# A change to a kernel

A Trainium2 kernel in Tile for eight cores. Each change is traced through the code before it is run; then its result is given, and at the end why.

## The inputs

From the reference program:

~~~python
D_MODEL = 1024
BATCH = 1
SEQ = 1024
DEPTH = 1
D_MIX = D_MODEL
SC_WIDTH = D_MIX // 4
SC_GROUPS = 4
SC_KERNEL = 3
GDN_WIDTH = D_MIX // 2
GDN_HEADS = 4
GDN_HEAD_DIM = GDN_WIDTH // GDN_HEADS
GDN_CONV = 4
GDN_CHUNK = 64
SB_WIDTH = D_MIX - SC_WIDTH - GDN_WIDTH
SB_HEADS = 4
SB_HEAD_DIM = SB_WIDTH // SB_HEADS
SB_BLOCK = 128
D_FF = 256 * ((8 * D_MODEL // 3 + 255) // 256)
FFN_CONV = 3
NORM_EPS = 1e-6
SPLIT_SIZES = (SC_WIDTH, SC_WIDTH, SC_WIDTH,
               GDN_WIDTH, GDN_WIDTH, GDN_WIDTH, GDN_WIDTH, GDN_HEADS, GDN_HEADS,
               SB_WIDTH, SB_WIDTH, SB_WIDTH)
D_IN_PROJ = 3 * SC_WIDTH + 4 * GDN_WIDTH + 2 * GDN_HEADS + 3 * SB_WIDTH
kernel_name = 'hymba_style_conv_gdn_stickbreaking_hybrid'
_drawn_inputs = setup_float32
def setup_float32(seed: int = 0) -> dict:
    key = jax.random.key(0)
    ks = jax.random.split(key, 16)
    f32 = jnp.float32
    nrm = lambda k, shape: jax.random.normal(k, shape, f32)
    dt = jnp.exp(jax.random.uniform(ks[6], (DEPTH, GDN_HEADS), f32, np.log(1e-3), np.log(1e-1)))
    return {
        'x': nrm(ks[0], (BATCH, SEQ, D_MODEL)),
        'w_norm_mix': 1.0 + 0.02 * nrm(ks[1], (DEPTH, D_MODEL)),
        'w_mix_in': nrm(ks[2], (DEPTH, D_MODEL, D_IN_PROJ)) * D_MODEL ** -0.5,
        'w_sconv': nrm(ks[3], (DEPTH, SC_KERNEL, SC_WIDTH)) * SC_KERNEL ** -0.5,
        'w_gdn_conv': nrm(ks[4], (DEPTH, GDN_CONV, 3 * GDN_WIDTH)) * GDN_CONV ** -0.5,
        'gdn_a_log': jnp.log(jax.random.uniform(ks[5], (DEPTH, GDN_HEADS), f32, 1.0, 16.0)),
        'gdn_dt_bias': dt + jnp.log(-jnp.expm1(-dt)),
        'w_gdn_norm': 1.0 + 0.02 * nrm(ks[7], (DEPTH, GDN_HEAD_DIM)),
        'w_mix_out': nrm(ks[8], (DEPTH, D_MIX, D_MODEL)) * D_MIX ** -0.5,
        'w_norm_ffn': 1.0 + 0.02 * nrm(ks[9], (DEPTH, D_MODEL)),
        'w_ffn_up': nrm(ks[10], (DEPTH, D_MODEL, 2 * D_FF)) * D_MODEL ** -0.5,
        'w_ffn_conv': nrm(ks[11], (DEPTH, FFN_CONV, 2 * D_FF)) * FFN_CONV ** -0.5,
        'w_ffn_down': nrm(ks[12], (DEPTH, D_FF, D_MODEL)) * D_FF ** -0.5,
        'w_norm_final': 1.0 + 0.02 * nrm(ks[13], (D_MODEL,)),
    }
def setup_float32(seed=0):
    import zlib
    import numpy as np
    out = dict(_drawn_inputs(seed))
    spreads = {}
    factors = {'w_gdn_norm': 7.349, 'w_norm_ffn': 4.347, 'w_norm_final': 2.742}
    for name, (base, spread) in spreads.items():
        noise = np.random.default_rng([zlib.crc32(name.encode()), seed]).standard_normal(out[name].shape)
        drawn = base * np.exp(spread * noise) if base else spread * noise
        out[name] = __import__('jax').numpy.asarray(drawn.astype(out[name].dtype))
    for name, factor in factors.items():
        out[name] = (out[name] * factor).astype(out[name].dtype)
    return out
def setup_inputs():
    return {k: jnp.asarray(v).astype(jnp.bfloat16) for k, v in setup_float32(0).items()}
~~~

## The kernel

This version passes the check below. Parts that the changes do not touch are left out, as marked.

~~~python
import contextlib
import numpy as np
import ml_dtypes
import concourse.bass as bass
from concourse import mybir
from concourse.libnrt import (
    PhysicalAddress,
    get_dma_mask_from_physical,
    logical_to_physical_core_id,
)
BF = mybir.dt.bfloat16
F32 = mybir.dt.float32
ACTF = mybir.ActivationFunctionType
ALU = mybir.AluOpType
PSUM = bass.MemoryType.PSUM
POOL = mybir.EngineType.Pool
RG = [list(range(8))]
EPS = 1e-6
NEG = -1e30
def input_shard_spec():
    return {"w_ffn_down": (None, "hbm", None)}
def _phys(arm, rank):
    lg = arm.logical - arm.logical % 8 + rank
    return logical_to_physical_core_id(lg, arm.node_id_4, trn_type="TRN2")
def _route(arm, src, dst):
    ps, pd = _phys(arm, src), _phys(arm, dst)
    return PhysicalAddress.from_phys(pd), get_dma_mask_from_physical(ps, pd)
def _exchange(tc, stream, shared, plan, acquire):
    dests = [[d for d, _, _ in plan(r)] for r in range(8)]
    with tc.collective(
        replica_groups=RG, shared_outs=shared, sems=1, stream=stream
    ) as cc:
        (sem,) = cc.sems
        for arm in tc.SwitchCoreId([POOL], n=256):
            me = arm.logical % 8
            if not dests[me]:
                cc.wait_entry_barrier(synchronizes=shared)
            for dst, out_ap, in_ap in plan(me):
                pa, mask = _route(arm, me, dst)
                cc.remote_dma(
                    out_ap,
                    in_ap,
                    remote_sem=sem,
                    pid=pa.pnc,
                    routing_id=pa.rid,
                    dma_engine_mask=mask,
                )
            inc = sum(
                _route(arm, r, me)[1].bit_count()
                for r in range(8)
                for d in dests[r]
                if d == me
            )
            if inc:
                cc.wait_inc(sem, inc, acquire=acquire)
I32 = mybir.dt.int32
SYNC = mybir.DependencyClass.Sync
ORD = {mybir.EngineType.PE, mybir.EngineType.Activation, mybir.EngineType.DVE}
NOSYNC = mybir.DependencyClass.NoSync
def _tables():
    P = 128
    i = np.arange(P)
    ident = np.eye(P)
    ones = np.ones((P, P))
    tri = np.where(i[:, None] >= i[None, :], -1.0, 0.0)
    strict = np.where(i[:, None] > i[None, :], 1.0, 0.0)
    upinc = np.where(i[None, :] >= i[:, None], 1.0, 0.0)
    def blk(n):
        return np.where(i[:, None] // n == i[None, :] // n, 1.0, 0.0)
    b8 = strict * blk(8)
    lv = [strict * (blk(2 * n) - blk(n)) for n in (8, 16, 32, 64)]
    later = np.where(i[None, :] <= i[:, None], NEG, 0.0)
    bf = np.concatenate(
        [ident, -ident, later, -ones, tri, strict, upinc, -b8] + [-m for m in lv], axis=1
    )
    f32 = np.concatenate([ones, upinc], axis=1)
    core = np.zeros((8, P, 16))
    for c in range(8):
        p = c // 2
        core[c, :, 0:3] = np.where(np.arange(3) < p, 0.0, NEG)[None, :]
        core[c, :, 8] = 0.0 if p == 0 else 1.0
    return (
        bf.astype(ml_dtypes.bfloat16),
        f32.astype(np.float32),
        core.astype(np.float32),
    )
def kernel(tc, ins, outs):
    nc = tc.nc
    V, A, G, T, S = nc.vector, nc.scalar, nc.gpsimd, nc.tensor, nc.sync
    bf_np, f32_np, core_np = _tables()
    bf_d = nc.inline_tensor(bf_np, name="tab_bf")
    f32_d = nc.inline_tensor(f32_np, name="tab_f32")
    core_d = nc.inline_tensor(core_np, name="tab_core")
    pid = S.partition_id()
    own_row = S.snap(pid * 128)
    pair_row = S.snap((pid // 2) * 256)
    halo_row = S.snap(((pid // 2) * 256 + 1021) % 1024)
    s128 = S.snap((pid % 2) * 128)
    s256 = S.snap((pid % 2) * 256)
    s2 = S.snap((pid % 2) * 2)
    s1408 = S.snap((pid % 2) * 1408)
    x_d = ins["x"][0]
    win = ins["w_mix_in"][0].rearrange("(k p) c -> p k c", p=128)
    def dep(later, earlier, cls):
        tc.add_manual_dep(
            later.ins, earlier.ins.name, mybir.DependencyInfo(cls, mybir.DependencyReason.DATA), reason="order"
        )
    with contextlib.ExitStack() as st:
        cp = st.enter_context(tc.tile_pool(name="cp", bufs=1))
        wk2 = st.enter_context(tc.tile_pool(name="wk2", bufs=2))
        cur_pool = [cp]
        def sb(shape, dt, name, pool=None):
            return (pool or cur_pool[0]).tile(shape, dt, name=name)
        chm = tc.tile_pool(name="ch", bufs=1)
        ch = chm.__enter__()
        cur_pool[0] = ch
        e1m = tc.tile_pool(name="e1", bufs=1)
        e1 = e1m.__enter__()
        KV = sb([128, 3, 512], BF, "KV", cp)
        MB = sb([128, 3, 512], BF, "MB", cp)
        YB = sb([128, 8, 128], BF, "YB", cp)
        HB = sb([128, 2, 1024], BF, "HB", cp)
        HL = sb([128, 16], BF, "HL", cp)
        sqz = sb([128, 512], BF, "sqz")
        rowsA = sb([128, 3, 256], BF, "rowsA", e1)
        rowsS = sb([128, 128], BF, "rowsS", e1)
        rowsB = sb([128, 1408], BF, "rowsB", e1)
        sx = sb([128, 4], F32, "sx")
        mhalf = sb([128, 8], F32, "mhalf", cp)
        wz = sb([128, 512], BF, "wz", cp)
        tiny = sb([128, 8], F32, "tiny", cp)
        G.memset(tiny[:], 0.0)
        G.memset(mhalf[:], -0.5)
        V.memset(wz[:], 0.0)
        MB5 = MB[:].rearrange("p s (h c) -> p s h c", h=2)
        V.memset(sx[:], 1.0)
        V.memset(KV[:], 0.0)
        V.memset(HL[:], 0.0)
        V.memset(MB5[:, :, :, 128:256], 0.0)
        V.memset(sqz[:], 0.0)
        tb = sb([128, 12 * 128], BF, "tb", cp)
        tf = sb([128, 256], F32, "tf")
        tcore = sb([128, 16], F32, "tcore")
        xt = [sb([128, 1024], BF, f"xt{b}", e1) for b in range(2)]
        xh = sb([128, 1024], BF, "xh", e1)
        wmix = sb([128, 1024], BF, "wmix", e1)
        idt = sb([128, 128], BF, "idt", cp)
        alog = sb([128, 2], BF, "alog", e1)
        ea = sb([128, 2], F32, "ea")
        A.dma_start(out=wmix[:], in_=ins["w_norm_mix"][0:1, :].partition_broadcast(128))
        A.dma_start(out=idt[:], in_=bf_d[:, 0:128])
        S.dma_start(out=alog[:], in_=ins["gdn_a_log"][0:1, bass.ds(s2, 2)].partition_broadcast(128))
        for b in range(2):
            S.dma_start(out=xt[b][:], in_=x_d[bass.ds(pair_row + b * 128, 128), :])
        S.dma_start(out=xh[0:3, :], in_=x_d[bass.ds(halo_row, 3), :])
        S.dma_start(out=tcore[:], in_=core_d[bass.ds(pid, 1)].rearrange("a p f -> (a p) f"))
        gcv = ins["w_gdn_conv"][0].rearrange("k (j c) -> k j c", j=3)
        S.dma_start(out=rowsA[0:4], in_=gcv[:, :, bass.ds(s256, 256)])
        def wload(name, start, width, dyn):
            t = sb([128, 8, width], BF, "w_" + name, e1)
            S.dma_start(out=t[:], in_=win[:, :, bass.ds(dyn + start, width)])
            return t
        wg = sb([128, 8, 2, 2], BF, "wg", e1)
        wgd = win[:, :, 2816:2824].rearrange("p k (y h) -> p k y h", y=2)
        for y in range(2):
            S.dma_start(out=wg[:, :, y, :], in_=wgd[:, :, y, bass.ds(s2, 2)])
        w_k = wload("k", 1280, 256, s256)
        dtb = sb([128, 2], BF, "dtb", e1)
        S.dma_start(out=dtb[:], in_=ins["gdn_dt_bias"][0:1, bass.ds(s2, 2)].partition_broadcast(128))
        S.dma_start(out=tb[:], in_=bf_d[:, :])
        S.dma_start(out=tf[:], in_=f32_d[:, :])
        S.dma_start(out=rowsS[0:3, :], in_=ins["w_sconv"][0][:, bass.ds(s128, 128)])
        w_sk = wload("sk", 3080, 128, s128)
        w_sv = wload("sv", 3336, 128, s128)
# ... lines 175 to 178 left out
        w_sc = [wload(f"sc{j}", 256 * j, 128, s128) for j in range(3)]
        fc = ins["w_ffn_conv"][0]
        S.dma_start(out=rowsB[0:3, :], in_=fc[:, bass.ds(s1408, 1408)])
        S.dma_start(out=rowsB[3:6, :], in_=fc[:, bass.ds(s1408 + 2816, 1408)])
        wgn = sb([128, 128], BF, "wgn")
        S.dma_start(out=wgn[:], in_=ins["w_gdn_norm"][0:1, :].partition_broadcast(128))
        xo = sb([128, 1024], BF, "xo")
        S.dma_start(out=xo[:], in_=x_d[bass.ds(own_row, 128), :])
        wnf = sb([128, 1024], BF, "wnf", cp)
        wo = sb([128, 8, 1024], BF, "wo", cp)
        wup = [sb([128, 8, 2, 256], BF, f"wup{j}", cp) for j in range(3)]
        def load_after(gate, out, in_):
            d = S.dma_start(out=out, in_=in_)
            dep(d, gate, SYNC)
        wod = ins["w_mix_out"][0]
        wup_d = ins["w_ffn_up"][0].rearrange("(k p) c -> p k c", p=128)
        wdn_d = ins["w_ffn_down"][0].rearrange("(j p) c -> p j c", p=128)
        def load_wo(gate):
            for i, r0 in enumerate((0, 256, 384, 768, 128, 512, 640, 896)):
                load_after(gate, wo[:, i, :], wod[r0 : r0 + 128, :])
        def load_wup(gate, j):
            w = 256 if j < 5 else 128
            for gv in range(2):
                load_after(
                    gate, wup[j][:, :, gv, :], wup_d[:, :, bass.ds(s1408 + gv * 2816 + j * 256, w)]
                )
        tbl = [tb[:, 128 * i : 128 * i + 128] for i in range(12)]
        _, nident, mlater, nones, trin, mstrict, mupinc, mb8 = tbl[:8]
        ident = idt[:]
        mlv = tbl[8:12]
        onesf = tf[:, 0:128]
        utf = tf[:, 128:256]
        def bc4(ap, n=4):
            return ap.unsqueeze(1).broadcast_to([128, n, 128])
        V.tensor_copy(
            MB5[:, :, :, 0:128], ident.unsqueeze(1).unsqueeze(1).broadcast_to([128, 3, 2, 128])
        )
        def rstd(dst, ss, n, scale, eps=EPS, np_=128):
            tmp = wk2.tile([128, 8], F32, name="rtmp")
            V.tensor_scalar(tmp[0:np_, 0:n], ss, scale, eps, ALU.mult, ALU.add)
            G.tensor_tensor(dst, tmp[0:np_, 0:n], mhalf[0:np_, 0:n], ALU.pow)
        pm = tc.tile_pool(name="pm", bufs=1, space=PSUM)
        pmp = pm.__enter__()
        def ps(tag, dt=F32, n=512):
            bufs = {"pj": 2, "g": 4, "sb": 2}[tag]
            return pmp.tile([128, n], dt, name=tag, tag=tag, bufs=bufs)
        def halves(out, in_, first):
            e = (A.copy, V.tensor_copy) if first else (V.tensor_copy, A.copy)
            e[0](out[:, 0], in_[:, 0])
            e[1](out[:, 1], in_[:, 1])
        def warm(lhs, n):
            o = ps("pj")
            for _ in range(n):
                T.matmul(o[:], lhsT=lhs, rhs=wz[:], start=True, stop=True)
        hT = sb([128, 8, 260], BF, "hT", e1)
        scr = sb([128, 1024], BF, "scr", cp)
        xw = [sb([128, 1024], BF, f"xw{b}", e1) for b in range(2)] + [xh]
        dgr = [sb([128, 128], BF, f"dgr{b}", e1) for b in range(3)]
        rx = sb([128, 4], F32, "rx")
        order = tc.manual_schedule(engines=ORD)
        order.__enter__()
        warm(wz[:, 0:128], 24)
        A.activation(ea[:], alog[:], ACTF.Exp)
        A.activation(tiny[:, 4:5], tiny[:, 5:6], ACTF.Softplus)
        def spread(b, evs, tag):
            dst = hT[:, :, 4 + 128 * b : 132 + 128 * b]
            for n in range(2):
                tp = ps(tag)
                for k in range(4):
                    kk_ = 4 * n + k
                    T.matmul(
                        tp[:, k * 128 : (k + 1) * 128], lhsT=xw[b][:, kk_ * 128 : (kk_ + 1) * 128],
                        rhs=dgr[b][:], start=True, stop=True,
                    )
                evs[n](dst[:, 4 * n : 4 * n + 4, :], tp[:].rearrange("p (k t) -> p k t", k=4))
        A.activation(scr[:], xt[0][:], ACTF.Square, accum_out=sx[:, 0:1])
        V.tensor_tensor(xw[0][:], xt[0][:], wmix[:], ALU.mult)
        rstd(rx[:, 0:1], sx[:, 0:1], 1, 1.0 / 1024)
        A.activation(scr[:], xt[1][:], ACTF.Square, accum_out=sx[:, 1:2])
        V.tensor_tensor(xw[1][:], xt[1][:], wmix[:], ALU.mult)
        V.tensor_scalar(dgr[0][:], ident, rx[:, 0:1], None, ALU.mult)
        A.activation(scr[0:3, :], xh[0:3, :], ACTF.Square, accum_out=sx[0:3, 2:3])
        rstd(rx[:, 1:2], sx[:, 1:2], 1, 1.0 / 1024)
        V.tensor_tensor(xw[2][0:3, :], xh[0:3, :], wmix[0:3, :], ALU.mult)
        V.tensor_scalar(dgr[1][:], ident, rx[:, 1:2], None, ALU.mult)
        rstd(rx[0:3, 2:3], sx[0:3, 2:3], 1, 1.0 / 1024, np_=3)
        spread(0, (V.tensor_copy, A.copy), "pj")
        V.tensor_scalar(
            dgr[2][0:3, 0:3], ident[0:3, 0:3], rx[0:3, 2:3], tcore[0:3, 8:9], ALU.mult, ALU.mult
        )
        spread(1, (A.copy, V.tensor_copy), "g")
        warm(wz[:, 0:128], 3)
        tp = ps("g")
        tp3 = tp[:, 0:32].rearrange("p (k t) -> p k t", k=8)
        for k in range(8):
            T.matmul(
                tp3[:, k, 0:3], lhsT=xw[2][0:3, k * 128 : (k + 1) * 128], rhs=dgr[2][0:3, 0:3],
                start=True, stop=True,
            )
        V.tensor_copy(hT[:, :, 1:4], tp3[:, :, 0:3])
        cwg = sb([128, 3, 2, 4], F32, "cwg")
        tp = ps("g", BF, 1024)
        tp4 = tp[:, 0:24].rearrange("p (j h k) -> p j h k", j=3, h=2)
        for j in range(3):
            for h in range(2):
                T.transpose(tp4[:, j, h, :], rowsA[0:4, j, 128 * h : 128 * h + 128], ident[0:4, 0:4])
        V.tensor_copy(cwg[:], tp4)
        dg = sb([128, 3, 2, 4, 128], BF, "dg", e1)
        def proj(w, c0):
            pj = ps("pj")
            for k in range(8):
                T.matmul(
                    pj[:, 0:259], lhsT=w[:, k, c0 : c0 + 128], rhs=hT[:, k, 1:260],
                    start=(k == 0), stop=(k == 7),
                )
            return pj
        def proj_u(w, h):
            pj = proj(w, 128 * h)
            u = wk2.tile([128, 259], BF, name="u")
            A.copy(u[:], pj[:, 0:259])
            return u
        def conv(cps, j, h, u):
            for k in range(4):
                T.matmul(
                    cps[:, 256 * h : 256 * h + 256], lhsT=dg[:, j, h, k, :], rhs=u[:, k : k + 256],
                    start=(k == 0), stop=(k == 3),
                )
        def diag(e, j, h):
            for k in range(4):
                e.tensor_scalar(dg[:, j, h, k, :], ident, cwg[:, j, h, k : k + 1], None, ALU.mult)
        def sq4(name, bufs=None):
            return ch.tile([128, 4, 128], BF, name=name, bufs=bufs)
        def pair(t, g):
            return t[:, 2 * g : 2 * g + 2, :]
        s_v = sb([128, 4], F32, "s_v")
        s_w = sb([128, 4], F32, "s_w")
# ... lines 315 to 321 left out
        YT = sb([128, 2, 4, 128], BF, "YT")
        WU = sb([128, 4, 256], BF, "WU")
        W = WU[:, :, 0:128]
        U = WU[:, :, 128:256]
        MM = sb([128, 2, 2, 128], BF, "MM")
        M0t = sb([128, 2, 128], BF, "M0t")
        mbm = sb([128, 512], BF, "mbm")
        cw = sb([128, 11, 8], F32, "cw", cp)
        c_q = sb([128, 4], F32, "c_q")
        c_q2 = sb([128, 4], F32, "c_q2")
# ... lines 332 to 338 left out
        def i4(t):
            return t[:].rearrange("p (i t) -> p i t", i=4)
        def bcs(ap):
            return ap.unsqueeze(2).broadcast_to([128, 4, 128])
        def acc2(g, terms):
            o = ps("g", F32, 256)
            for c in range(2):
                i = 2 * g + c
                for n, (lhs, rhs) in enumerate(terms):
                    T.matmul(
                        o[:, 128 * c : 128 * c + 128],
                        lhsT=lhs[:, i, :] if lhs.shape[1] == 4 else lhs,
                        rhs=rhs[:, i, :] if rhs.shape[1] == 4 else rhs,
                        start=(n == 0), stop=(n == len(terms) - 1),
                    )
            return o[:].rearrange("p (i t) -> p i t", i=2)
        def ev(n, out, in_):
            (A.copy if n % 2 == 0 else V.tensor_copy)(out, in_)
        def chain():
            S2t, N2, N2t, F4, Yt = (sq4(n) for n in ("S2t", "N2", "N2t", "F4", "Yt"))
# ... lines 359 to 377 left out
            for l in range(4):
                Z = sq4("Z", 2)
# ... lines 380 to 434 left out
        def hq(ap):
            return ap.rearrange("p (h q) -> p h q", h=2)
        def keys(u):
            return own[:, 0, 1 - u, :] if u < 2 else KVk[:, (7 - u) // 2, 0, (7 - u) % 2, :]
        def vals(u):
            return own[:, 1, 1 - u, :] if u < 2 else KVk[:, (7 - u) // 2, 1, (7 - u) % 2, :]
        def zmm(u, stop):
            z = ps("sb")
# ... lines 443 to 453 left out
        def bias(u):
            return 0.0 if u < 2 else tcore[:, (7 - u) // 2 : (7 - u) // 2 + 1]
        def wid(u):
            return 256 if u == 0 else 512
        rs = [None] * 8
        av_box = []
        def soft(u):
            z = zmm(u, True)
            A.activation(sp[:, u, 0 : wid(u)], z[:, 0 : wid(u)], ACTF.Softplus, bias=bias(u))
            if u == 1:
                t = wk2.tile([128, 512], BF, name="rs", bufs=6)
# ... lines 465 to 469 left out
            elif 2 <= u < 7:
                t = wk2.tile([128, 512], BF, name="rs", bufs=6)
                V.tensor_tensor(t[:], rs[u][:], sp[:, u, :], ALU.add)
                rs[u + 1] = t
        def expo(u):
            z = zmm(u, False)
            T.matmul(z[:, 0 : wid(u)], lhsT=trin, rhs=sp[:, u, 0 : wid(u)], start=False, stop=(u == 0))
            if u == 1:
                T.matmul(hq(z[:])[:, :, 128:256], lhsT=nones, rhs=hq(sp[:, 0, 0:256]), start=False, stop=True)
            elif u > 1:
                T.matmul(z[:], lhsT=nones, rhs=rs[u][:], start=False, stop=True)
            at = wk2.tile([128, 512], BF, name="at", bufs=3)
            A.activation(at[:, 0 : wid(u)], z[:, 0 : wid(u)], ACTF.Exp, bias=bias(u))
            return at
        def avmm(u, at):
            if not av_box:
                av_box.append(ps("pj"))
            av = av_box[0]
            for h in range(2):
                n, c = (128, 128) if u == 0 else (256, 0)
                T.matmul(
                    av[64 * h : 64 * h + 64, c : 256], lhsT=vals(u)[:, 64 * h : 64 * h + 64],
                    rhs=at[:, n * h : n * h + n], start=(u == 1), stop=(u == 7), skip_group_check=True,
                )
        def filler():
            pv = ps("pj")
# ... lines 496 to 519 left out
            ktp = ps("pj", BF)
            for i in range(4):
                T.transpose(ktp[:, 128 * i : 128 * i + 128], kT[:, i, :], ident)
            cps = ps("sb")
# ... lines 524 to 535 left out
            vtp = ps("pj", BF)
# ... lines 537 to 545 left out
            cps = ps("sb")
# ... lines 547 to 555 left out
            pz = ps("pj")
# ... lines 557 to 566 left out
            kq = ps("pj")
# ... lines 568 to 575 left out
            ssq = ps("pj")
# ... lines 577 to 599 left out
            tp = ps("pj", BF, 1024)
# ... lines 601 to 625 left out
                    tp = ps("pj", BF, 1024)
# ... lines 627 to 670 left out
        beta = sb([128, 4], F32, "beta")
        V.tensor_scalar(beta[:], gb[:].rearrange("p h b -> p (h b)"), 0.5, 0.5, ALU.mult, ALU.add)
        cps = ps("sb")
        conv(cps, 1, 0, u0)
# ... lines 675 to 679 left out
        def decay(g):
            for i in (2 * g, 2 * g + 1):
                A.activation(dif[:, i, :], gbc3[:, i, :], ACTF.Abs, bias=ngc[:, i : i + 1])
            A.activation(pair(dsym, g), pair(dif, g), ACTF.Exp, scale=-1.0)
        decay(0)
        V.tensor_tensor(pair(dl, 0), pair(dsym, 0), bc4(mstrict, 2), ALU.mult)
        th = scr[:].bitcast(F32)
        A.activation(th, cps[:], ACTF.Tanh, scale=0.5)
        V.scalar_tensor_tensor(
            kT[:].rearrange("p i t -> p (i t)"), th, 1.0, cps[:], ALU.add, ALU.mult
        )
        pj = proj(w_sk, 0)
        decay(1)
        A.copy(kvm[:, 0:256], pj[:, 3:259])
        sqk = sb([128, 2, 4, 128], BF, "sqk")
        V.tensor_tensor(sqk[:, 0], kT[:], kT[:], ALU.mult)
# ... lines 696 to 704 left out
        next(fill)
        A.activation(eGb[:], gbc3, ACTF.Exp)
        A.activation(ekd[:], ekd[:], ACTF.Exp)
        A.activation(eG[:], gc[:], ACTF.Exp)
        A.activation(eGC[:], gcl[:], ACTF.Exp)
        A.activation(tiny[:, 6:7], tiny[:, 5:6], ACTF.Silu)
        ssp = ps("g")
        for i in range(4):
            T.matmul(ssp[:, i : i + 1], lhsT=sqk[:, 0, i, :], rhs=nones[:, 0:1], start=True, stop=True)
        kk = ps("pj")
        for i in range(4):
            T.matmul(kk[:, 128 * i : 128 * i + 128], lhsT=kT[:, i, :], rhs=kT[:, i, :], start=True, stop=True)
        ssk = sb([128, 4], F32, "ssk")
        V.tensor_scalar(ssk[:], ssp[:, 0:4], -1.0, 4.0 * EPS, ALU.mult, ALU.add)
        s_l = sb([128, 4], F32, "s_l")
        V.reciprocal(s_l[:], ssk[:])
# ... lines 721 to 724 left out
        L = sq4("L")
        N = sq4("N")
# ... lines 727 to 734 left out
        def rest(n):
            for _ in range(n):
                next(fill, None)
        pm0 = ps("g", F32, 256)
        for h in range(2):
            o = pm0[:, 128 * h : 128 * h + 128]
            T.matmul(o, lhsT=ident, rhs=dE[:, 2 * h, :], start=True, stop=False)
            T.matmul(o, lhsT=W[:, 2 * h, :], rhs=nKd[:, 2 * h, :], start=False, stop=True)
        V.tensor_copy(M0t[:].rearrange("p h t -> p (h t)"), pm0[:])
        rest(1)
# ... lines 745 to 754 left out
        for j in (1, 2):
            pss = ps("g")
            for h in range(2):
                T.matmul(pss[:, 128 * h : 128 * h + 128], lhsT=MB5[:, j, h, 0:128], rhs=cur[:, h, :], start=True, stop=True)
            dst = S2s[:] if j == 1 else Sst[:, :, 0, :]
            V.tensor_tensor(dst, pss[:, 0:256].rearrange("p (h c) -> p h c", h=2), MB5[:, j, :, 128:256], ALU.add)
            cur = dst
            rest(1)
# ... lines 763 to 765 left out
        V.tensor_tensor(
            Sst[:, :, 1, :], pss[:, 0:256].rearrange("p (h c) -> p h c", h=2),
            Bs[:].rearrange("p (h b) c -> p h b c", h=2)[:, :, 0, :], ALU.add,
        )
        rest(1)
        po = ps("g")
        for i in (0, 2, 1, 3):
            T.matmul(po[:, 128 * i : 128 * i + 128], lhsT=PT[:, i, :], rhs=U[:, i, :], start=True, stop=False)
            T.matmul(po[:, 128 * i : 128 * i + 128], lhsT=nET[:, i, :], rhs=Sst[:, i // 2, i % 2, :], start=False, stop=True)
        so = sb([128, 4], F32, "so")
        for i in range(4):
            A.activation(scr[:, 0:128], po[:, 128 * i : 128 * i + 128], ACTF.Square, accum_out=so[:, i : i + 1])
        yg = sq4("yg")
        V.tensor_tensor(
# ... lines 780 to 784 left out
        rstd(fo[:], so[:], 4, 1.0 / 128)
        rest(2)
        V.tensor_tensor(fo[:], fo[:], c_q[:], ALU.mult)
        dfo = sq4("dfo")
        tp = ps("g")
        for i in range(4):
            h, b = i // 2, i % 2
            V.tensor_scalar(dfo[:, i, :], ident, fo[:, i : i + 1], None, ALU.mult)
            c = 2 * b + h
            T.matmul(tp[:, 128 * c : 128 * c + 128], lhsT=yg[:, c, :], rhs=dfo[:, i, :], start=True, stop=True)
        tp4 = tp[:].rearrange("p (b h t) -> p b h t", b=2, h=2)
        A.copy(YT[:, 0, 1:3, :], tp4[:, 0])
        A.copy(YT[:, 1, 1:3, :], tp4[:, 1])
        for _ in fill:
            pass
        e1m.__exit__(None, None, None)
        e2m = tc.tile_pool(name="e2", bufs=1, reuse_waits="tile")
        cur_pool[0] = e2m.__enter__()
        warm(YT[:, 0, 1, :], 10)
        YBf = YB[:].rearrange("p a t -> p (a t)")
        _exchange(
            tc, "y", [YB[:]],
            lambda me: [
                (me - me % 2 + b, YBf[:, 512 * (me % 2) : 512 * (me % 2) + 512],
                 YT[:, b].rearrange("p a t -> p (a t)"))
                for b in range(2)
            ],
            [YB[:]],
        )
        x2 = sb([128, 1024], F32, "x2", cp)
        r2 = sb([128, 4], F32, "r2")
        xw2 = sb([128, 1024], BF, "xw2")
        pmos = []
        for n in range(2):
            sl = slice(512 * n, 512 * n + 512)
            pmo = ps("pj")
            T.matmul(pmo[:], lhsT=ident, rhs=xo[:, sl], start=True, stop=False)
            for a in range(8):
                T.matmul(pmo[:], lhsT=YB[:, a, :], rhs=wo[:, a, sl], start=False, stop=(a == 7))
            A.activation(scr[:, sl], pmo[:], ACTF.Square, accum_out=r2[:, n : n + 1])
            V.tensor_tensor(xw2[:, sl], pmo[:], wnf[:, sl], ALU.mult)
            pmos.append(pmo)
        V.tensor_tensor(r2[:, 2:3], r2[:, 0:1], r2[:, 1:2], ALU.add)
        rstd(r2[:, 3:4], r2[:, 2:3], 1, 1.0 / 1024)
        dr2 = sb([128, 128], BF, "dr2")
        V.tensor_scalar(dr2[:], ident, r2[:, 3:4], None, ALU.mult)
        hs = sb([128, 8, 128], BF, "hs")
        hl = sb([128, 8, 2], BF, "hl")
        for n in range(2):
            tp = ps("g")
            for k in range(4):
                kk_ = 4 * n + k
                T.matmul(
                    tp[:, k * 128 : (k + 1) * 128], lhsT=xw2[:, kk_ * 128 : (kk_ + 1) * 128], rhs=dr2[:],
                    start=True, stop=True,
                )
            tp3 = tp[:].rearrange("p (k t) -> p k t", k=4)
            (A.copy if n == 0 else V.tensor_copy)(hs[:, 4 * n : 4 * n + 4], tp3)
        V.tensor_copy(hl[:], hs[:, :, 126:128])
        for n in range(2):
            (A.copy if n == 0 else V.tensor_copy)(x2[:, 512 * n : 512 * n + 512], pmos[n][:])
        warm(hs[:, 0, :], 10)
        hsf = hs[:].rearrange("p k t -> p (k t)")
        hlf = hl[:].rearrange("p k t -> p (k t)")
        def hplan(me):
            out = []
            if me % 2 == 1:
                out += [(r, HL[:], hlf) for r in (me + 1, me + 2) if r < 8]
            out += [(me - me % 2 + b, HB[:, me % 2, :], hsf) for b in range(2)]
            return out
        _exchange(tc, "h2", [HB[:], HL[:]], hplan, [HB[:], HL[:]])
        e2m.__exit__(None, None, None)
        chm.__exit__(None, None, None)
        cur_pool[0] = st.enter_context(tc.tile_pool(name="late", bufs=1, reuse_waits="tile"))
        wup.append(sb([128, 8, 2, 256], BF, "wup3"))
        wup.append(sb([128, 8, 2, 256], BF, "wup4"))
        wup.append(sb([128, 8, 2, 128], BF, "wup5"))
        wdn = sb([128, 11, 1024], BF, "wdn")
        wnl = sb([128, 1024], BF, "wnl")
        RP0 = sb([128, 1024], BF, "RP0")
        RP1 = [sb([128, 512], BF, f"RP1{n}") for n in range(2)]
        OUT0 = sb([128, 4, 1024], BF, "OUT0")
        OUT1 = [sb([128, 2, 1024], BF, f"OUT1{i}") for i in range(2)]
        for t in [RP0] + RP1:
            G.memset(t[:], 0.0)
        H = sb([128, 8, 258], BF, "H")
        V.tensor_copy(H[:, :, 0:2], HL[:].rearrange("p (k t) -> p k t", k=8))
        V.tensor_copy(H[:, :, 2:130], HB[:, 0].rearrange("p (k t) -> p k t", k=8))
        h_last = V.tensor_copy(H[:, :, 130:258], HB[:, 1].rearrange("p (k t) -> p k t", k=8))
        load_wup(h_last, 3)
        load_wup(h_last, 4)
        load_wup(h_last, 5)
        for j0 in range(0, 11, 4):
            j1 = min(j0 + 4, 11)
            load_after(h_last, wdn[:, j0:j1, :], wdn_d[:, j0:j1, :])
        load_after(
            h_last, wnl[:], ins["w_norm_final"].rearrange("(a d) -> a d", a=1).partition_broadcast(128)
        )
        pm.__exit__(None, None, None)
        order.__exit__(None, None, None)
        pf = st.enter_context(tc.tile_pool(name="pf", bufs=1, space=PSUM, reuse_waits="tile"))
        acc = [[pf.tile([128, 512], F32, name=f"dn{b}{n}") for n in range(2)] for b in range(2)]
        hid = []
        order = tc.manual_schedule(engines={mybir.EngineType.PE})
        order.__enter__()
        for j in range(11):
            gv_sb = []
            for gv in range(2):
                pu = pf.tile([128, 512], F32, name="up", tag="up", bufs=4)
                for k in range(8):
                    T.matmul(
                        pu[:, 0:258], lhsT=wup[j // 2][:, k, gv, 128 * (j % 2) : 128 * (j % 2) + 128],
                        rhs=H[:, k, :], start=(k == 0), stop=(k == 7),
                    )
                c = 3 * gv
                t0 = wk2.tile([128, 256], F32, name=f"t0{gv}")
                A.mul(t0[:], pu[:, 2:258], cw[:, j, c + 2 : c + 3])
                t1 = wk2.tile([128, 256], F32, name=f"t1{gv}")
                V.scalar_tensor_tensor(t1[:], pu[:, 1:257], cw[:, j, c + 1 : c + 2], t0[:], ALU.mult, ALU.add)
                t2 = wk2.tile([128, 256], BF, name=f"t2{gv}")
                V.scalar_tensor_tensor(t2[:], pu[:, 0:256], cw[:, j, c : c + 1], t1[:], ALU.mult, ALU.add)
                gv_sb.append(t2)
            sg = wk2.tile([128, 256], BF, name="sg")
            A.activation(sg[:], gv_sb[0][:], ACTF.Silu)
            hd = sb([128, 256], BF, f"hid{j}")
            V.tensor_tensor(hd[:], sg[:], gv_sb[1][:], ALU.mult)
            hid.append(hd)
        def down(b, n, js):
            for j in js:
                T.matmul(
                    acc[b][n][:], lhsT=hid[j][:, 128 * b : 128 * b + 128],
                    rhs=wdn[:, j, 512 * n : 512 * n + 512], start=(j == 0), stop=(j == 10),
                )
        down(0, 0, range(10))
        down(0, 1, range(9))
        down(0, 0, [10])
        down(0, 1, [9, 10])
        down(1, 0, range(11))
        down(1, 1, range(11))
        order.__exit__(None, None, None)
        out_d = outs[0][0].rearrange("(p b r) d -> b r p d", p=4, b=2)
        H0, H1 = slice(0, 512), slice(512, 1024)
        order = tc.manual_schedule(engines={mybir.EngineType.DVE, mybir.EngineType.Activation})
        order.__enter__()
        x3 = [sb([128, 1024], F32, f"x3{b}") for b in range(2)]
        pp0 = sb([128, 1024], BF, "pp0")
        pp1 = [sb([128, 512], BF, f"pp1{n}") for n in range(2)]
        x5 = [sb([128, 1024], F32, f"x5{b}") for b in range(2)]
        of = [sb([128, 1024], BF, f"of{b}") for b in range(2)]
        r3 = [sb([128, 4], F32, f"r3{b}") for b in range(2)]
        def partial(name, b, dst, src):
            _exchange(tc, name, [dst[:]], lambda me: [(me - me % 2 + b, dst[:], src[:])] if me % 2 != b else [], [dst[:]])
        def merge(b, n, sl, rp):
            V.tensor_tensor(x3[b][:, sl], x3[b][:, sl], rp, ALU.add)
            A.activation(scr[:, sl], x3[b][:, sl], ACTF.Square, accum_out=r3[b][:, n : n + 1])
        A.copy(pp0[:, H0], acc[0][0][:])
        V.tensor_copy(pp0[:, 512:768], acc[0][1][:, 0:256])
        A.copy(pp0[:, 768:1024], acc[0][1][:, 256:512])
        partial("p0", 0, RP0, pp0)
        V.tensor_tensor(x3[0][:, H0], x2[:, H0], acc[0][0][:], ALU.add)
        V.tensor_tensor(x3[0][:, H1], x2[:, H1], acc[0][1][:], ALU.add)
        A.copy(pp1[0][:], acc[1][0][:])
        partial("p1a", 1, RP1[0], pp1[0])
        V.tensor_tensor(x3[1][:, H0], x2[:, H0], acc[1][0][:], ALU.add)
        merge(0, 0, H0, RP0[:, H0])
        merge(0, 1, H1, RP0[:, H1])
        V.tensor_tensor(x5[0][:, H0], x3[0][:, H0], wnl[:, H0], ALU.mult)
        V.tensor_tensor(r3[0][:, 2:3], r3[0][:, 0:1], r3[0][:, 1:2], ALU.add)
        rstd(r3[0][:, 3:4], r3[0][:, 2:3], 1, 1.0 / 1024)
        V.tensor_tensor(x5[0][:, H1], x3[0][:, H1], wnl[:, H1], ALU.mult)
        A.copy(pp1[1][:], acc[1][1][:])
        partial("p1b", 1, RP1[1], pp1[1])
        V.tensor_tensor(x3[1][:, H1], x2[:, H1], acc[1][1][:], ALU.add)
        A.mul(of[0][:, H0], x5[0][:, H0], r3[0][:, 3:4])
        V.tensor_scalar(of[0][:, H1], x5[0][:, H1], r3[0][:, 3:4], None, ALU.mult)
        _exchange(
            tc, "o0", [OUT0[:]],
            lambda me: [(0, OUT0[:, me // 2, :], of[0][:])] if me % 2 == 0 else [], [OUT0[:]],
        )
        with tc.If(pid == 0):
            S.dma_start(out=out_d[0], in_=OUT0[:])
        merge(1, 0, H0, RP1[0][:])
        V.tensor_tensor(x5[1][:, H0], x3[1][:, H0], wnl[:, H0], ALU.mult)
        merge(1, 1, H1, RP1[1][:])
        V.tensor_tensor(x5[1][:, H1], x3[1][:, H1], wnl[:, H1], ALU.mult)
        V.tensor_tensor(r3[1][:, 2:3], r3[1][:, 0:1], r3[1][:, 1:2], ALU.add)
        rstd(r3[1][:, 3:4], r3[1][:, 2:3], 1, 1.0 / 1024)
        A.mul(of[1][:, H0], x5[1][:, H0], r3[1][:, 3:4])
        V.tensor_scalar(of[1][:, H1], x5[1][:, H1], r3[1][:, 3:4], None, ALU.mult)
        for i in range(2):
            dst = OUT1[i]
            _exchange(
                tc, f"o1{i}", [dst[:]],
                lambda me: [(0, dst[:, me // 2 - 2 * i, :], of[1][:])] if me in (4 * i + 1, 4 * i + 3) else [],
                [dst[:]],
            )
            with tc.If(pid == 0):
                S.dma_start(out=out_d[1][:, 2 * i : 2 * i + 2, :], in_=dst[:])
        order.__exit__(None, None, None)
~~~

## The check

Each version is built for the chip and then run in the instruction-level simulator with its race detector on. The run must end, and the outputs must be finite and agree with the reference within bounds. A version can fail by a data race, a semaphore race, a deadlock, NaN or inf, wrong values, a read of memory that it has not written, or a refusal by the build. The simulator fills memory that was never written with NaN and refuses most reads of bytes that still belong to an earlier tile. Tile gives a tile its slot at its first write; tiles of one tag take their slots in the order in which the code first writes them, while other ready work may be reordered; a deadlock over slots is found when the kernel is built. The race detector takes semaphore waits and drains, with what follows from them, as order. Queue order serves between TensorE's matmuls and transposes, except in the row-tile case below; on another engine it does not order a compute instruction's write after an earlier compute instruction's read, whatever the distance. It also counts as data races, when nothing orders them, two engines on one PSUM bank and 32-partition quadrant, reads included; two matmuls from different row tiles of one tiling mode into one bank and quadrant; and two Pool instructions in which different Q7 cores both read or both write the same 16 partitions, the cores being counted from each operand's start partition. A wait on an engine's compute instruction covers its earlier compute instructions. Most reads of SBUF or PSUM bytes last written under another tensor's name are refused, padding included.

## Change 1, to the kernel above

~~~diff
--- before.py
+++ after.py
@@ -99,6 +99,11 @@
     s256 = S.snap((pid % 2) * 256)
     s2 = S.snap((pid % 2) * 2)
     s1408 = S.snap((pid % 2) * 1408)
+    wo_row = [[S.snap(par * m + r) for r, m in ((0, 128), (256, 256), (384, 256), (768, 128))]
+              for par in (pid % 2, (pid + 1) % 2)]
+    pid_t = T.partition_id()
+    t512 = T.snap((pid_t % 2) * 512)
+    t128 = [T.snap(((pid_t + 1) % 2) * 128), T.snap((pid_t % 2) * 128)]
     x_d = ins["x"][0]
     win = ins["w_mix_in"][0].rearrange("(k p) c -> p k c", p=128)
     def dep(later, earlier, cls):
@@ -118,9 +123,9 @@
         e1 = e1m.__enter__()
         KV = sb([128, 3, 512], BF, "KV", cp)
         MB = sb([128, 3, 512], BF, "MB", cp)
-        YB = sb([128, 8, 128], BF, "YB", cp)
-        HB = sb([128, 2, 1024], BF, "HB", cp)
-        HL = sb([128, 16], BF, "HL", cp)
+        YB = sb([128, 4, 128], BF, "YB", cp)
+        HO = sb([128, 8, 132], BF, "HO", cp)
+        hs = sb([128, 8, 128], BF, "hs", cp)
         sqz = sb([128, 512], BF, "sqz")
         rowsA = sb([128, 3, 256], BF, "rowsA", e1)
         rowsS = sb([128, 128], BF, "rowsS", e1)
@@ -135,7 +140,7 @@
         MB5 = MB[:].rearrange("p s (h c) -> p s h c", h=2)
         V.memset(sx[:], 1.0)
         V.memset(KV[:], 0.0)
-        V.memset(HL[:], 0.0)
+        V.memset(HO[:], 0.0)
         V.memset(MB5[:, :, :, 128:256], 0.0)
         V.memset(sqz[:], 0.0)
         tb = sb([128, 12 * 128], BF, "tb", cp)
@@ -194,8 +199,8 @@
         wup_d = ins["w_ffn_up"][0].rearrange("(k p) c -> p k c", p=128)
         wdn_d = ins["w_ffn_down"][0].rearrange("(j p) c -> p j c", p=128)
         def load_wo(gate):
-            for i, r0 in enumerate((0, 256, 384, 768, 128, 512, 640, 896)):
-                load_after(gate, wo[:, i, :], wod[r0 : r0 + 128, :])
+            for i, r0 in enumerate(wo_row[0] + wo_row[1]):
+                load_after(gate, wo[:, i, :], wod[bass.ds(r0, 128), :])
         def load_wup(gate, j):
             w = 256 if j < 5 else 128
             for gv in range(2):
@@ -217,8 +222,7 @@
             tmp = wk2.tile([128, 8], F32, name="rtmp")
             V.tensor_scalar(tmp[0:np_, 0:n], ss, scale, eps, ALU.mult, ALU.add)
             G.tensor_tensor(dst, tmp[0:np_, 0:n], mhalf[0:np_, 0:n], ALU.pow)
-        pm = tc.tile_pool(name="pm", bufs=1, space=PSUM)
-        pmp = pm.__enter__()
+        pmp = st.enter_context(tc.tile_pool(name="pm", bufs=1, space=PSUM))
         def ps(tag, dt=F32, n=512):
             bufs = {"pj": 2, "g": 4, "sb": 2}[tag]
             return pmp.tile([128, n], dt, name=tag, tag=tag, bufs=bufs)
@@ -800,35 +804,33 @@
         e1m.__exit__(None, None, None)
         e2m = tc.tile_pool(name="e2", bufs=1, reuse_waits="tile")
         cur_pool[0] = e2m.__enter__()
-        warm(YT[:, 0, 1, :], 10)
-        YBf = YB[:].rearrange("p a t -> p (a t)")
+        YTf = YT[:].rearrange("p b a t -> p (b a t)")
         _exchange(
             tc, "y", [YB[:]],
-            lambda me: [
-                (me - me % 2 + b, YBf[:, 512 * (me % 2) : 512 * (me % 2) + 512],
-                 YT[:, b].rearrange("p a t -> p (a t)"))
-                for b in range(2)
-            ],
+            lambda me: [(me ^ 1, YB[:].rearrange("p a t -> p (a t)"), YT[:, 1 - me % 2].rearrange("p a t -> p (a t)"))],
             [YB[:]],
         )
         x2 = sb([128, 1024], F32, "x2", cp)
         r2 = sb([128, 4], F32, "r2")
         xw2 = sb([128, 1024], BF, "xw2")
-        pmos = []
+        pmos = [ps("pj") for n in range(2)]
         for n in range(2):
             sl = slice(512 * n, 512 * n + 512)
-            pmo = ps("pj")
-            T.matmul(pmo[:], lhsT=ident, rhs=xo[:, sl], start=True, stop=False)
-            for a in range(8):
-                T.matmul(pmo[:], lhsT=YB[:, a, :], rhs=wo[:, a, sl], start=False, stop=(a == 7))
-            A.activation(scr[:, sl], pmo[:], ACTF.Square, accum_out=r2[:, n : n + 1])
-            V.tensor_tensor(xw2[:, sl], pmo[:], wnf[:, sl], ALU.mult)
-            pmos.append(pmo)
+            T.matmul(pmos[n][:], lhsT=ident, rhs=xo[:, sl], start=True, stop=False)
+            for a in range(4):
+                T.matmul(
+                    pmos[n][:], lhsT=YTf[:, bass.ds(t512 + 128 * a, 128)], rhs=wo[:, a, sl], start=False, stop=False
+                )
+        for n in range(2):
+            sl = slice(512 * n, 512 * n + 512)
+            for a in range(4):
+                T.matmul(pmos[n][:], lhsT=YB[:, a, :], rhs=wo[:, 4 + a, sl], start=False, stop=(a == 3))
+            A.activation(scr[:, sl], pmos[n][:], ACTF.Square, accum_out=r2[:, n : n + 1])
+            V.tensor_tensor(xw2[:, sl], pmos[n][:], wnf[:, sl], ALU.mult)
         V.tensor_tensor(r2[:, 2:3], r2[:, 0:1], r2[:, 1:2], ALU.add)
         rstd(r2[:, 3:4], r2[:, 2:3], 1, 1.0 / 1024)
         dr2 = sb([128, 128], BF, "dr2")
         V.tensor_scalar(dr2[:], ident, r2[:, 3:4], None, ALU.mult)
-        hs = sb([128, 8, 128], BF, "hs")
         hl = sb([128, 8, 2], BF, "hl")
         for n in range(2):
             tp = ps("g")
@@ -843,16 +845,29 @@
         V.tensor_copy(hl[:], hs[:, :, 126:128])
         for n in range(2):
             (A.copy if n == 0 else V.tensor_copy)(x2[:, 512 * n : 512 * n + 512], pmos[n][:])
-        warm(hs[:, 0, :], 10)
         hsf = hs[:].rearrange("p k t -> p (k t)")
-        hlf = hl[:].rearrange("p k t -> p (k t)")
+        hl3 = hl[:]
         def hplan(me):
             out = []
             if me % 2 == 1:
-                out += [(r, HL[:], hlf) for r in (me + 1, me + 2) if r < 8]
-            out += [(me - me % 2 + b, HB[:, me % 2, :], hsf) for b in range(2)]
+                out += [(r, HO[:, :, c : c + 2], hl3) for r, c in ((me + 1, 130), (me + 2, 0)) if r < 8]
+                out += [(me - 1, HO[:, :, 2:130], hs[:])]
+            else:
+                out += [(me + 1, HO[:, :, 2:130], hs[:]), (me + 1, HO[:, :, 130:132], hl3), (me, HO[:, :, 0:2], hl3)]
             return out
-        _exchange(tc, "h2", [HB[:], HL[:]], hplan, [HB[:], HL[:]])
+        _exchange(tc, "h2", [HO[:]], hplan, [HO[:]])
+        ups = []
+        def up_own(t):
+            j, gv = t // 2, t % 2
+            pu = ps("g" if t < 4 or t >= 8 else ("sb" if t < 6 else "pj"))
+            for k in range(8):
+                T.matmul(
+                    pu[:, 132:260], lhsT=wup[j // 2][:, k, gv, 128 * (j % 2) : 128 * (j % 2) + 128],
+                    rhs=hs[:, k, :], start=(k == 0), stop=(k == 7),
+                )
+            ups.append(pu)
+        for t in range(8):
+            up_own(t)
         e2m.__exit__(None, None, None)
         chm.__exit__(None, None, None)
         cur_pool[0] = st.enter_context(tc.tile_pool(name="late", bufs=1, reuse_waits="tile"))
@@ -867,10 +882,7 @@
         OUT1 = [sb([128, 2, 1024], BF, f"OUT1{i}") for i in range(2)]
         for t in [RP0] + RP1:
             G.memset(t[:], 0.0)
-        H = sb([128, 8, 258], BF, "H")
-        V.tensor_copy(H[:, :, 0:2], HL[:].rearrange("p (k t) -> p k t", k=8))
-        V.tensor_copy(H[:, :, 2:130], HB[:, 0].rearrange("p (k t) -> p k t", k=8))
-        h_last = V.tensor_copy(H[:, :, 130:258], HB[:, 1].rearrange("p (k t) -> p k t", k=8))
+        h_last = G.tensor_copy(tiny[0:1, 2:3], HO[0:1, 0, 0:1])
         load_wup(h_last, 3)
         load_wup(h_last, 4)
         load_wup(h_last, 5)
@@ -880,39 +892,41 @@
         load_after(
             h_last, wnl[:], ins["w_norm_final"].rearrange("(a d) -> a d", a=1).partition_broadcast(128)
         )
-        pm.__exit__(None, None, None)
         order.__exit__(None, None, None)
-        pf = st.enter_context(tc.tile_pool(name="pf", bufs=1, space=PSUM, reuse_waits="tile"))
-        acc = [[pf.tile([128, 512], F32, name=f"dn{b}{n}") for n in range(2)] for b in range(2)]
         hid = []
         order = tc.manual_schedule(engines={mybir.EngineType.PE})
         order.__enter__()
         for j in range(11):
             gv_sb = []
             for gv in range(2):
-                pu = pf.tile([128, 512], F32, name="up", tag="up", bufs=4)
+                t = 2 * j + gv
+                if t >= 8:
+                    up_own(t)
+                pu = ups[t]
                 for k in range(8):
                     T.matmul(
-                        pu[:, 0:258], lhsT=wup[j // 2][:, k, gv, 128 * (j % 2) : 128 * (j % 2) + 128],
-                        rhs=H[:, k, :], start=(k == 0), stop=(k == 7),
+                        pu[:, 0:132], lhsT=wup[j // 2][:, k, gv, 128 * (j % 2) : 128 * (j % 2) + 128],
+                        rhs=HO[:, k, :], start=(k == 0), stop=(k == 7),
                     )
+                v = pu[:, 0:260].rearrange("p (b t) -> p b t", b=2)
                 c = 3 * gv
-                t0 = wk2.tile([128, 256], F32, name=f"t0{gv}")
-                A.mul(t0[:], pu[:, 2:258], cw[:, j, c + 2 : c + 3])
-                t1 = wk2.tile([128, 256], F32, name=f"t1{gv}")
-                V.scalar_tensor_tensor(t1[:], pu[:, 1:257], cw[:, j, c + 1 : c + 2], t0[:], ALU.mult, ALU.add)
-                t2 = wk2.tile([128, 256], BF, name=f"t2{gv}")
-                V.scalar_tensor_tensor(t2[:], pu[:, 0:256], cw[:, j, c : c + 1], t1[:], ALU.mult, ALU.add)
+                t0 = wk2.tile([128, 2, 128], F32, name=f"t0{gv}")
+                A.mul(t0[:], v[:, :, 2:130], cw[:, j, c + 2 : c + 3])
+                t1 = wk2.tile([128, 2, 128], F32, name=f"t1{gv}")
+                V.scalar_tensor_tensor(t1[:], v[:, :, 1:129], cw[:, j, c + 1 : c + 2], t0[:], ALU.mult, ALU.add)
+                t2 = wk2.tile([128, 2, 128], BF, name=f"t2{gv}")
+                V.scalar_tensor_tensor(t2[:], v[:, :, 0:128], cw[:, j, c : c + 1], t1[:], ALU.mult, ALU.add)
                 gv_sb.append(t2)
-            sg = wk2.tile([128, 256], BF, name="sg")
+            sg = wk2.tile([128, 2, 128], BF, name="sg")
             A.activation(sg[:], gv_sb[0][:], ACTF.Silu)
             hd = sb([128, 256], BF, f"hid{j}")
-            V.tensor_tensor(hd[:], sg[:], gv_sb[1][:], ALU.mult)
+            V.tensor_tensor(hd[:].rearrange("p (b t) -> p b t", b=2), sg[:], gv_sb[1][:], ALU.mult)
             hid.append(hd)
+        acc = [[ps("sb" if b == 0 else "pj") for n in range(2)] for b in range(2)]
         def down(b, n, js):
             for j in js:
                 T.matmul(
-                    acc[b][n][:], lhsT=hid[j][:, 128 * b : 128 * b + 128],
+                    acc[b][n][:], lhsT=hid[j][:, bass.ds(t128[b], 128)],
                     rhs=wdn[:, j, 512 * n : 512 * n + 512], start=(j == 0), stop=(j == 10),
                 )
         down(0, 0, range(10))
~~~

### Trace

1. The diff, in order.
 - Offsets: eight `S.snap` values in `wo_row`, and on TensorE `pid_t`, `t512`, `t128`.
 - Tiles: `YB` shrinks to [128,4,128]. `HB` and `HL` give way to `HO` [128,8,132], and `hs` moves to pool `cp`. The `HL` memset becomes a `HO` memset.
 - `load_wo` uses dynamic rows.
 - `pm` is now held by `st` to the end.
 - Exchange "y" sends one block to `me ^ 1`, and the `warm` calls go.
 - Both `pmos` groups are open at once, own half first.
 - `hplan` sends pieces of `HO`.
 - `up_own` is new, using tags g, sb and pj.
 - `H` goes, and `h_last` becomes a Pool copy.
 - `pf` goes. The up loop fills 0:132 of each bank and views it as two blocks of 130. `acc` comes from sb and pj, and `down` uses `t128`.

2. Does `wo` still match its y rows? The old order was parity 0 at 0, 256, 384, 768 and parity 1 at 128, 512, 640, 896. For parity 1, `par * m + r` gives 0+128, 256+256, 384+256 and 768+128, which are 128, 512, 640, 896. Thus `wo[:, 0:4]` holds the core's own rows and `wo[:, 4:8]` its partner's. The highest row end is 896+128 = 1024, in bounds.

3. Does each core receive the right y? Core 2 (parity 0) sends `YT[:, 1]` to core 3, and core 3 sends `YT[:, 0]` to core 2. Each needs the partner's heads for its own token block: parity 0 gets block 0, parity 1 gets block 1. The own half is `YTf` at `t512 + 128 * a`, which is block = parity, slot a. The last end is 512+384+128 = 1024. `YB[:, a]` multiplies `wo[:, 4 + a]`, the partner's rows. The sum has the same eight terms plus the residual.

4. Semaphore of "y": core 2 receives only from core 3, so `inc` is that one mask's bit count. `dests[me]` is never empty. `YB` is read by TensorE only after the acquire, and the own-half matmuls do not read it.

5. `pmos` banks: the two pj slots hold two groups open together. Each group has its own bank, so one `start=True` cannot clear the other's bits. Within a bank the ident matmul starts, four follow, and four more end with `stop=(a == 3)`. No other pj tile is written before `ups[6]`.

6. Who fills `HO`? Take four cores.
 - Core 0 gets 2:130 from core 1 (`me - 1`), and 0:2 from itself, its own last two tokens and hence the halo of block 1. Columns 130:132 keep the memset zero, right for the sequence start.
 - Core 1 gets 2:130 and 130:132 from core 0; 0:2 stays zero, right for block 0.
 - Core 2 gets 130:132 from core 1 (c = 130), 2:130 from core 3, 0:2 from itself.
 - Core 3 gets 0:2 from core 1 (`me + 2`, c = 0), and 2:130 and 130:132 from core 2.
 - Core 7's targets 8 and 9 are dropped by `if r < 8`.

 The column ranges are disjoint, so no byte has two remote writers.

7. Semaphore of "h2": `for d in dests[r] if d == me` counts a repeated destination twice, so core 3 counts two masks from core 2 and one from core 1. Core 2 counts core 1, itself and core 3, three in all. Counts and sends agree.

8. Could a remote write meet the local `V.memset(HO[:], 0.0)`? `HO` is in `shared_outs`, and every core sends, so the collective's entry covers it as it covered the memset `HL`. The new operands are three-dimensional, with `HO[:, :, c : c + 2]` in 4-byte runs. Dim 0 alone is the partition, as the Trainium skill's SBUF page demands, and source and destination shapes are both [128,8,2] or [128,8,128]. About 1,024 short runs over 16 engines stay far below the stated HWDGE limit.

9. Does `hs` live long enough? It is in `cp`, is written by the two evacuations and never again. The DMAs and `up_own` only read it. Space: the `cp` entries fall from 2048+4096+32 to 1024+2112+2048 bytes, the `e2` pool loses `hs`, and `late` loses `H`.

10. PSUM of `up_own`. t = 0..3 take the four g banks, 4 and 5 the sb banks, 6 and 7 the pj banks. For pj, t = 6 waits on the reads of `pmos[0]`, whose copy into `x2` is issued earlier; no cycle. In the loop t = 8 takes the slot of t = 0, which j = 0 consumed; t = 21 takes that of t = 17, consumed at j = 8. PE order places `up_own(8)` after the group of `ups[7]`, so all eight early tiles have been finished by PE before a slot is reused.

11. The second group in the same bank: the 132:260 group is closed, then 0:132 starts with `start=(k == 0)`. The PSUM page says that clears bits over the whole bank but not data, so 132:260 keeps its sums and nothing later accumulates there. The halves use disjoint columns, and both matmul groups are full-height. `v` reads 0:260, all written.

12. Convolution: `v[:, 0]` is columns 0:130 (halo, partner), and `v[:, 1]` is 130:260 (halo 130:132, own 132:260). Taps 2:130, 1:129 and 0:128 match the old three shifts. ScalarE and VectorE share the bank in turn, since `t1` needs `t0` and `t2` needs `t1`.

13. `hid` has the partner in 0:128 and own in 128:256. `acc[b]` means absolute block b. `t128[0]` is 128 on even cores and 0 on odd; `t128[1]` is the reverse. Both pick the right half, ending at 256. The tail, which keeps `acc[b]` on the core of parity b, is unchanged.

14. `acc` slots: sb after t = 4 and 5, pj after t = 6 and 7, all consumed by j = 3. First writes run (0,0), (0,1), (1,0), (1,1), the order of the `ps` calls. Eight banks stay in total.

15. `h_last`: Pool copies SBUF to SBUF, one partition from partition 0, after the Pool wait on `HO`. Column 2 of `tiny` has no other printed use than the memset. The added Pool instruction starts at partition 0 like the memsets around it, so the Q7 cores agree. The loads still wait through `SYNC`.

16. `up_own` t < 8 needs `wup[0]` and `wup[1]`, loaded in lines left out; PE would wait on those loads. The late loads serve j >= 6 and depend on `h_last`, which needs no later PE work.

17. Weighing: no fault follows from the printed lines. The riskiest new access is the pieced remote write of `HO` read by TensorE in `rhs=HO[:, k, :]`; the disjoint columns of `hplan` and `[HO[:]]` as acquire close it. Residual doubt rests on register offsets in TensorE's stationary operand and three-dimensional remote DMAs. The forecast is a pass.

Verdict before the run: it passes the check (chance of passing: 82 in 100).

### Result

The version was refused by the build.

~~~text
AssertionError: expected contiguous dims after the partition dim: ap=[[1056, 128], [132, 8], [1, 128]]
~~~

## Trying a fix

The message rejects an access pattern of 128 partitions with row step 1056, then `[132, 8]` and `[1, 128]`. `HO` has 8 * 132 = 1056 elements per partition, so this is `HO[:, :, 2:130]`, passed to `cc.remote_dma` by `hplan`. Its eight runs of 128 lie 132 apart, so the dims after the partition do not merge. The halo targets `HO[:, :, c : c + 2]`, `HO[:, :, 130:132]` and `HO[:, :, 0:2]` have the same slip. The change set this off by replacing the contiguous `HB` and `HL` targets. A repair can let every send land in one contiguous run per partition and space the columns locally. Dense landing tiles and three VectorE copies into `HO` do that, and keep the split matmuls and `hplan` routing; the sources are flattened too.

~~~diff
--- before.py
+++ after.py
@@ -125,5 +125,6 @@
         MB = sb([128, 3, 512], BF, "MB", cp)
         YB = sb([128, 4, 128], BF, "YB", cp)
-        HO = sb([128, 8, 132], BF, "HO", cp)
+        HB = sb([128, 1024], BF, "HB", cp)
+        HL = sb([128, 32], BF, "HL", cp)
         hs = sb([128, 8, 128], BF, "hs", cp)
         sqz = sb([128, 512], BF, "sqz")
@@ -141,5 +142,5 @@
         V.memset(sx[:], 1.0)
         V.memset(KV[:], 0.0)
-        V.memset(HO[:], 0.0)
+        V.memset(HL[:], 0.0)
         V.memset(MB5[:, :, :, 128:256], 0.0)
         V.memset(sqz[:], 0.0)
@@ -847,14 +848,14 @@
             (A.copy if n == 0 else V.tensor_copy)(x2[:, 512 * n : 512 * n + 512], pmos[n][:])
         hsf = hs[:].rearrange("p k t -> p (k t)")
-        hl3 = hl[:]
+        hlf = hl[:].rearrange("p k t -> p (k t)")
         def hplan(me):
             out = []
             if me % 2 == 1:
-                out += [(r, HO[:, :, c : c + 2], hl3) for r, c in ((me + 1, 130), (me + 2, 0)) if r < 8]
-                out += [(me - 1, HO[:, :, 2:130], hs[:])]
+                out += [(r, HL[:, c : c + 16], hlf) for r, c in ((me + 1, 16), (me + 2, 0)) if r < 8]
+                out += [(me - 1, HB[:], hsf)]
             else:
-                out += [(me + 1, HO[:, :, 2:130], hs[:]), (me + 1, HO[:, :, 130:132], hl3), (me, HO[:, :, 0:2], hl3)]
+                out += [(me + 1, HB[:], hsf), (me + 1, HL[:, 16:32], hlf), (me, HL[:, 0:16], hlf)]
             return out
-        _exchange(tc, "h2", [HO[:]], hplan, [HO[:]])
+        _exchange(tc, "h2", [HB[:], HL[:]], hplan, [HB[:], HL[:]])
         ups = []
         def up_own(t):
@@ -883,4 +884,8 @@
         for t in [RP0] + RP1:
             G.memset(t[:], 0.0)
+        HO = sb([128, 8, 132], BF, "HO")
+        V.tensor_copy(HO[:, :, 2:130], HB[:].rearrange("p (k t) -> p k t", k=8))
+        V.tensor_copy(HO[:, :, 130:132], HL[:, 16:32].rearrange("p (k t) -> p k t", k=8))
+        V.tensor_copy(HO[:, :, 0:2], HL[:, 0:16].rearrange("p (k t) -> p k t", k=8))
         h_last = G.tensor_copy(tiny[0:1, 2:3], HO[0:1, 0, 0:1])
         load_wup(h_last, 3)
~~~

Every remote operand of "h2" is now one run of 1024 or 16 elements per partition, and the number of sends per core is unchanged. The copies write all 132 columns of `HO`, with missing halos zero from `HL`. The four affected `cp` tiles take 5184 bytes, against 6176 before change 1, and `HO` takes 2112 in `late`, where `H` took 4128. The register-offset matmuls and shared PSUM tags remain untested and may hide a second fault. Chance of passing: 77 in 100.

The patched version passed the check.

The run confirms that dense landing tiles remove the refusal and that the register-offset matmuls and shared PSUM tags, feared in the forecast, pass the check; the patched version was not run on a chip. The patch cures the fault. It gives up landing directly in `HO`: three VectorE copies now stand between arrival and `rhs=HO[:, k, :]`, and the gate `h_last` waits on them too. No other printed exchange needs mending. No hunk was tested alone.

## Why change 1 failed

The deciding rule is that an SBUF operand of `cc.remote_dma`, as used here, must be contiguous after the partition dim. The build's message gives the rule and one pattern but names no call; the pattern fits the destination `HO[:, :, 2:130]`. That the halo targets and the sources fall under the same rule is inferred from its wording. Before the change every operand of this exchange was flat: `HB[:, me % 2, :]`, `HL[:]`, `hsf` and `hlf`. The spacing of columns was made afterwards, by the VectorE copies into `H`, where a strided output is allowed.

On a chip. The build refuses this version, so no program exists and nothing reaches a chip.

The trace in hindsight. Step 8 went wrong. It saw "`HO[:, :, c : c + 2]` in 4-byte runs" and passed it because dim 0 alone is the partition and the shapes match. Neither point shows that a remote DMA takes a strided operand.

Its descriptor limit did not apply either: the Trainium skill's DMA page gives that limit for DMAs issued from SP or ACT, while `_exchange` opens `tc.SwitchCoreId([POOL], n=256)`.

Step 17 named this very access as the riskiest and closed it with disjoint columns and the acquire. Those answer a race, not legality. It left three-dimensional remote DMAs as residual doubt, which was the right place to look.

Printed signs were there. The old exchanges "y" and "h2" rearranged `YB`, `YT`, `hs` and `hl` to flat views first, and the changed "y" still does. The changed code also leaves `hsf` without a use after dropping it for `hs[:]`. The patched version takes `hsf` up again.

To carry over. When a change turns the operand of `cc.remote_dma` from a flat row into a column slice of a 3-D tile, write out its [step, count] pairs and check that the dims after the partition fold into one contiguous run. Disjoint bytes and matching shapes do not settle that.
